# A change to a kernel

A Trainium2 kernel in raw Bass. Each change is traced through the code before it is run; then its result is given, and at the end why.

## The inputs

From the reference program:

~~~python
D_MODEL = 1024
BATCH = 1
SEQ = 256
DEPTH = 2
N_MIXERS = 4
RMS_EPS = 1e-6
LN_EPS = 1e-5
NEG_INF = -1e30
BIG = 1e9
D_FF = -(-8 * D_MODEL // (3 * 256)) * 256
CONV_WIDTH = 31
NSA_HEAD_DIM = 64
NSA_HEADS = D_MODEL // NSA_HEAD_DIM
NSA_KV_GROUPS = 4
NSA_CMP_BLOCK = 32
NSA_CMP_STRIDE = 16
NSA_SLC_BLOCK = 64
NSA_TOP_N = 16
NSA_LOCAL_BLOCKS = 2
NSA_WINDOW = 512
NSA_Q_CHUNK = 32
NSA_PROJ = NSA_HEADS * NSA_HEAD_DIM + 6 * NSA_KV_GROUPS * NSA_HEAD_DIM + 3 * NSA_HEADS
ROPE_THETA = 500000.0
ROPE_DIMS = NSA_HEAD_DIM // 4
S5_GROUP = 16
S5_STATE = 64
S5_N_GROUPS = D_MODEL // S5_GROUP
POOL_WINDOWS = (2, 4, 8, 16)
POOL_GROUP = D_MODEL // len(POOL_WINDOWS)
N_A_LAYERS = DEPTH // 2
N_B_LAYERS = DEPTH - N_A_LAYERS
N_META = 16
EPS = 1e-6
NEG_INF_2 = -1e30
D_FF_2 = 2816
GLA_HEADS = 4
GLA_DK = D_MODEL // 2 // GLA_HEADS
GLA_DV = D_MODEL // GLA_HEADS
GLA_QK = GLA_HEADS * GLA_DK
GLA_V = GLA_HEADS * GLA_DV
GLA_RANK = 16
GLA_TAU = 16.0
CHUNK = 64
N_Q_HEADS = 16
def setup_inputs(seed=0):
    out = dict(first_inputs(seed))
    for name, value in second_inputs(seed + 1).items():
        if name != "x":
            out[name + "_2"] = value
    return out
def setup_inputs(seed=0):
    import zlib
    import numpy as np
    out = dict(_drawn_inputs(seed))
    spreads = {}
    factors = {'nsa_q_gain': 8.0,
     'nsa_k_gain': 8.0,
     'nsa_cmp_pos': 6.304,
     'nsa_cmp_b1': 5.514,
     'gla_norm_2': 14.813,
     'kv_norm_2': 14.544,
     'swa_sinks_2': 48.154}
    for name, (base, spread) in spreads.items():
        noise = np.random.default_rng([zlib.crc32(name.encode()), seed]).standard_normal(out[name].shape)
        drawn = base * np.exp(spread * noise) if base else spread * noise
        out[name] = __import__('jax').numpy.asarray(drawn.astype(out[name].dtype))
    for name, factor in factors.items():
        out[name] = (out[name] * factor).astype(out[name].dtype)
    return out
~~~

## The kernel

This version passes the check below. Parts that the changes do not touch are left out, as marked.

~~~python
from contextlib import ExitStack
import numpy as np_
import concourse.bass as bass
from concourse import mybir
ALU = mybir.AluOpType
ACT = mybir.ActivationFunctionType
AX = mybir.AxisListType
F32 = mybir.dt.float32
F32R = mybir.dt.float32r
I32 = mybir.dt.int32
P = 128
D = 1024
KD = D // P
SEQ = 256
META = 16
L = SEQ + META
# ... lines 17 to 33 left out
STAGES = [("conv_in", 16), ("conv_out", 8), ("ffn0_a", FFN_A), ("ffn0_b", FFN_B),
# ... lines 35 to 38 left out
          ("ffn4_a", FFN_A), ("ffn4_b", FFN_B), ("swa_q", 8), ("swa_out", 8),
          ("ffn5_a", FFN_A), ("ffn5_b", FFN_B)]
BASE, TILE, SIZE = {}, {}, {}
HALVES = TILES = 0
for _name, _n in STAGES:
    BASE[_name], TILE[_name], SIZE[_name] = HALVES, TILES, _n
# ... lines 45 to 59 left out
POST_GAIN = {u: COL["g2"] + 48 * (n // 3) + 8 * (1 + 2 * (n % 3)) for n, u in enumerate(range(5, 11))}
# ... lines 61 to 67 left out
class Chain:
    def __init__(self, eng, sem):
        self.eng, self.sem, self.n, self.i, self.per, self.at = eng, sem, 0, None, 0, 0
    def __call__(self, ins):
        self.n += 1
        ins.then_inc(self.sem, 1)
        self.eng.wait_ge(self.sem, self.n if self.i is None else self.n + self.i * self.per)
# ... lines 75 to 77 left out
    def leave(self, rounds):
        if self.i is not None:
# ... lines 80 to 87 left out
def build(nc, a, out, upto):
    with ExitStack() as ctx:
        def sb(name, shape, dt=F32):
            return ctx.enter_context(nc.sbuf_tensor(name, shape, dt))
        def sem(name):
            return ctx.enter_context(nc.semaphore(name))
        x = sb("x", [P, KD, L])
        xh, xl = sb("xh", [P, KD, L], F32R), sb("xl", [P, KD, L], F32R)
        sq = sb("sq", [P, KD, L])
        y = sb("y", [P, KD, L])
        sumsq, root, rx, ry = sb("sumsq", [P, L]), sb("root", [P, L]), sb("rx", [P, L]), sb("ry", [P, L])
# ... lines 99 to 108 left out
        ones, ones4 = sb("ones", [P, P]), sb("ones4", [P, P])
        eps = sb("eps", [P, 5])
        sqrt_set = sb("sqrt_set", [P, 1])
        tok_root, tok_inv = sb("tok_root", [P, 3]), sb("tok_inv", [P, 3])
        scr = sb("scr", [P, SCRATCH])
        acc = [ctx.enter_context(nc.psum_tensor(f"acc{i}", [P, 512], F32)) for i in range(4)]
        stat = ctx.enter_context(nc.psum_tensor("stat", [P, 512], F32))
        mix = [ctx.enter_context(nc.psum_tensor(f"mix{i}", [P, 512], F32)) for i in range(3)]
# ... lines 117 to 119 left out
        w_hi, w_lo, used, acc_used = sem("w_hi"), sem("w_lo"), sem("used"), sem("acc_used")
        x_new, x_sum = sem("x_new"), sem("x_sum")
        x_hi, x_lo = sem("x_hi"), sem("x_lo")
        sq_new, sum_ok, mean_ok, root_ok, rms_ok = (sem(n) for n in ("sq_new", "sum_ok", "mean_ok", "root_ok", "rms_ok"))
# ... lines 124 to 132 left out
        def c0(u):
            return 0 if 4 <= u <= 7 else META
        def cg(u):
            return max(c0(u), c0(u + 1))
        def norm_of(u, post=False):
            return u if u < 5 else 5 + 2 * (u - 5) + (not post)
        def bank(name, t):
            if name.startswith("ffn") and name.endswith("_a"):
                return (mix + acc)[t % 7]
            if name == "gla_r":
                return mix[t % 2]
            if name in ("nsa_kv", "nsa_gate"):
# ... lines 145 to 151 stand in the diff
            for _t in range(_n // KF_PARTS if _name.endswith("_b") else _n):
                _bank = [b is bank(_name, _t) for b in mix + acc].index(True)
                free_at.append(_last.get(_bank, 0))
                _last[_bank] = TILE[_name] + _t + 1
        def bank_free(pe, name, t):
            if free_at[TILE[name] + t]:
                pe.wait_ge(acc_used, free_at[TILE[name] + t])
        def stream_new(eng, u, k):
            if u < 5:
                eng.wait_ge(x_new, 8 * (u - 1) + k + 1)
            else:
                eng.wait_ge(x_sum, len(GROUPS) * (u - 5) + [n for n, (f, e) in enumerate(GROUPS) if f <= k < e][0] + 1)
        def token_blocks(c):
            return [(META, P), (META + P, P)] + ([] if c else [(0, META)])
        SPREAD = 240
        def spread(c):
            return stat[:, SPREAD + c:SPREAD + L]
        def halved(v):
            return v in [norm_of(u, True) for u in (5, 7, 8, 10)]
# ... lines 171 to 183 left out
        def conv_pe(pe, gemm, begin, opening):
            def still(n):
                for _ in range(n):
                    nc.tensor.matmul(mix[2][:, 0:P], ones[:], ident[:], start=True, stop=True)
            begin(0, ("conv_in", 0), ("conv_in", 1))
            for j in range(KD + 2):
                if 0 < j < KD:
                    gemm("conv_in", xh, xl, META, None, first=2 * j, last=2 * j + 2)
                if 0 < j <= KD:
# ... lines 193 to 196 left out
                    for n in range(PE_TAPS):
                        s = CONV - PE_TAPS + n
                        ins = nc.tensor.matmul(mix[1 + j % 2][:, 0:SEQ], cdiag[:, j % 2, n, :], cu[:, j - 1, s:s + SEQ],
                                               start=(n == 0), stop=(n == PE_TAPS - 1))
                    ins.then_inc(c_pe, 1)
                if j >= 2:
# ... lines 203 to 205 left out
                    ins = nc.tensor.matmul(mix[0][:, 0:SEQ], ones[:], cv[:, j - 2, :], start=(j == 2), stop=(j == KD + 1))
            ins.then_inc(c_mu, 1)
            still(10)
            for j in range(KD):
                pe.wait_ge(c_sq, j + 1)
                for b in range(2):
                    s = META + P * b
                    ins = nc.tensor.matmul((stat, mix[1])[b][:, 0:1], sq[:, j, s:s + P], ones[:, 0:1], start=(j == 0), stop=(j == KD - 1))
# ... lines 214 to 216 left out
            for b in range(2):
                s = SPREAD + META + P * b
                ins = nc.tensor.matmul(stat[:, s:s + P], tok_inv[:, b:b + 1].to_broadcast([P, P]), ident[:], start=True, stop=True)
            ins.then_inc(tok_spread, 1)
            still(6)
            opening([("conv_out", t) for t in range(4)], hh, hl, META, (m_hi, 0), (m_lo, 0))
# ... lines 223 to 231 left out
        def conv_act(act, step, ahead, residual):
# ... lines 233 to 257 left out
            act.wait_ge(mean_ok, 1)
            nc.scalar.activation(root[:, 0:1], eps[:, 0:1], ACT.Sqrt)
            for j in range(KD):
                act.wait_ge(c_d, j + 1)
                nc.scalar.activation(sq[:, j, META:], cv[:, j, :], ACT.Square).then_inc(c_sq, 1)
            act.wait_ge(c_var, 1)
            for b in range(2):
                ins = nc.scalar.activation(tok_root[:, b:b + 1], (stat, mix[1])[b][:, 0:1], ACT.Sqrt, bias=eps[:, 2:3])
# ... lines 266 to 273 left out
        def conv_dve(dve, step, ahead, tail):
# ... lines 275 to 286 left out
            for j in range(KD):
# ... lines 288 to 291 left out
                nc.vector.tensor_tensor(tg[:, j % 2, META:], bank("conv_in", 2 * j + 1)[:, 0:SEQ], rx[:, META:], ALU.mult).then_inc(c_g, 1)
                dve.wait_ge(c_g, j + 1)
                dve.sem_inc(acc_used, 2)
# ... lines 295 to 318 left out
            for j in range(KD):
                nc.vector.tensor_tensor(cv[:, j, :], cv[:, j, :], mix[0][:, 0:SEQ], ALU.subtract).then_inc(c_d, 1)
# ... lines 321 to 323 left out
            nc.vector.reciprocal(tok_inv[:, 0:2], tok_root[:, 0:2]).then_inc(tok_rec, 1)
# ... lines 325 to 337 left out
        ident, rot, bones, rowmask = sb("ident", [P, P]), sb("rot", [P, P]), sb("bones", [P, P]), sb("rowmask", [P, 4])
        cosT, sinT = sb("cosT", [P, SEQ + L]), sb("sinT", [P, SEQ + L])
# ... lines 340 to 380 left out
        def tables_signed(dve):
            dve.wait_ge(tab_ok, 4)
            nc.vector.tensor_scalar(sinT[:], sinT[:], col("rope_sign"), None, ALU.mult).then_inc(tab_ok, 1)
        def tables_act(act):
            act.wait_ge(tab_ok, 2)
            nc.scalar.activation(sinT[:], tang, ACT.Sin).then_inc(tab_ok, 1)
# ... lines 387 to 429 left out
        n_w, n_a, n_v, n_gate, n_sig, n_sq, n_mean, n_root, n_rec, n_perm, n_bc, n_used = (
            sem("n_" + s) for s in ("w", "a", "v", "gate", "sig", "sq", "mean", "root", "rec", "perm", "bc", "used"))
# ... lines 432 to 489 left out
        def nsa_pool_late(pool, step):
            pool.wait_ge(used, last("ffn0_b"))
            for g in range(4):
                pool.tensor_scalar(nrotg[:, g, :], rot[:], col("k_gain", g) if g < 3 else col("q_gain"), None, ALU.mult).then_inc(n_late, 1)
# ... lines 494 to 509 left out
        def nsa_pe(pe, gemm, begin, opening):
# ... lines 511 to 559 left out
            for t in range(2, 12):
                gemm("nsa_kv", xh, xl, META, None, first=t, last=t + 1)
                if t == 3:
                    pe.wait_ge(n_late, 9)
                    pe.wait_ge(root_ok, norm_of(2) + 1)
# ... lines 565 to 567 left out
                if t in VALUE_PARTS:
                    pe.wait_ge(n_w, 32)
                    pe.wait_ge(n_v, 2)
                    pe.wait_ge(acc_used, TILE["nsa_kv"])
# ... lines 572 to 614 left out
            pe.wait_ge(acc_used, TILE["nsa_q"] + 8)
            small("p", 13)
            mean(13)
            def scores(p):
                for n in (2 * p, 2 * p + 1):
                    if n >= 4:
                        pe.wait_ge(n_min, n - 3)
                    elif n == 3:
                        pe.wait_ge(n_csub, 2)
                for qt in range(2):
                    for n in (2 * p, 2 * p + 1):
                        j, h, b = UNITS[n]
                        pe.wait_ge(n_q, j + 1)
                        ins = nc.tensor.matmul(score_bank(n)[:, P * qt:P * qt + P * (qt + 1)], nq[DH * h:DH * h + DH, j, P * qt:P * qt + P],
                                               nk[DH * h:DH * h + DH, 2 + 2 * b + j // 4, 0:P * (qt + 1)], start=True, stop=True)
                        if qt:
                            ins.then_inc(n_s, 1)
            def turned(n):
# ... lines 633 to 642 left out
                if n < 8:
                    h, t, qt = n // 4, n // 2 % 2, n % 2
# ... lines 645 to 686 left out
        def nsa_act(act, step, ahead, residual):
# ... lines 688 to 692 left out
            def rooted(g):
                act.wait_ge(n_mean, (6, 14)[g])
                if g == 0:
                    nc.scalar.activation(nroot, mix[0][0:16, 0:SEQ], ACT.Sqrt, scale=1.0, bias=eps[0:16, 0:1]).then_inc(n_root, 1)
                else:
                    nc.scalar.activation(nqroot, mix[0][:, 0:32], ACT.Sqrt, scale=64.0, bias=eps[:, 4:5]).then_inc(n_root, 1)
# ... lines 699 to 781 left out
        def attn_hi(act, j, o, count, idx=1):
            act.wait_ge(o, count)
            nc.scalar.activation(hh[:, j, META:], mix[j % 2][:, 0:SEQ], ACT.Copy).then_inc(m_hi, 1)
        def attn_lo(dve, j, idx=1):
            dve.wait_ge(m_hi, 8 * idx + j + 1)
            nc.vector.tensor_tensor(hl[:, j, META:], mix[j % 2][:, 0:SEQ], hh[:, j, META:].bitcast(F32), ALU.subtract).then_inc(m_lo, 1)
        def nsa_dve(dve, step, ahead, tail):
            def tile(m):
                return nk[:, m, :] if m < 6 else nq[:, m - 6, :]
            def rotated(m, part=None):
                n, v = SMALL.index(("p", m)), tile(m)
                dve.wait_ge(n_perm, m + 1)
                if part != 1:
                    nc.vector.tensor_tensor(nt, small_bank("p", m)[:, 0:SEQ], sinT[:, 0:SEQ], ALU.mult).then_inc(n_used, 1)
# ... lines 796 to 810 left out
            def inverse(g):
                dve.wait_ge(n_root, g + 1)
                if g == 0:
                    nc.vector.reciprocal(nr[:, 0, :], nroot).then_inc(n_rec, 1)
# ... lines 815 to 830 left out
            for m in range(12):
# ... lines 832 to 841 left out
                dve.sem_inc(acc_used, 1)
# ... lines 843 to 846 left out
            nc.vector.tensor_tensor(tg[:, 0, META:], bank("nsa_gate", 0)[:, 0:SEQ], rx[:, META:], ALU.mult).then_inc(n_gate, 1)
            dve.wait_ge(n_gate, 1)
            dve.sem_inc(acc_used, 1)
            ahead(BASE["nsa_gate"])
            inverse(0)
            for m in range(KD):
                dve.wait_ge(used, BASE["nsa_q"] + m + 1)
                dve.wait_ge(mean_ok, 3)
# ... lines 855 to 857 left out
                dve.sem_inc(acc_used, 1)
# ... lines 859 to 981 left out
        g_sq, g_root, g_inv, g_hi, g_lo, g_ya, g_yd, g_t, g_f = (sem("g_" + s) for s in ("sq", "root", "inv", "hi", "lo", "ya", "yd", "t", "f"))
# ... lines 983 to 994 left out
        def gla_pe(pe, gemm, begin, opening):
# ... lines 996 to 1027 left out
            pe.wait_ge(acc_used, TILE["gla_r"])
# ... lines 1029 to 1090 left out
            pe.wait_ge(acc_used, TILE["gla_out"])
# ... lines 1092 to 1098 left out
        def gla_act(act, step, ahead, residual):
# ... lines 1100 to 1102 left out
            for n, (s, w) in enumerate(TOK):
                nc.scalar.activation(ge[0:w, n, :], mix[n][0:w, :], ACT.Abs).then_inc(g_e, 1)
# ... lines 1105 to 1131 left out
            for i in range(6):
# ... lines 1133 to 1135 left out
                nc.scalar.activation(gv[0:w, n, 512 * e:512 * e + 512], mix[i % 3][0:w, :], ACT.Copy).then_inc(g_vc, 1)
            for n in range(3):
                act.wait_ge(g_kt, n + 1)
                w = TOK[n][1]
                nc.scalar.activation(gkt[0:w, n, :], mix[n][0:w, :], ACT.Copy).then_inc(g_kc, 1)
# ... lines 1141 to 1159 left out
            def swish(m):
                act.wait_ge(g_r, m + 1)
                nc.scalar.activation(sq[:, m, :], sq[:, m, :], ACT.Silu).then_inc(g_rs, 1)
# ... lines 1163 to 1196 left out
        def gla_dve(dve, step, ahead, tail):
            def evac(name, m, out_, signal, count, scale=None):
# ... lines 1199 to 1207 left out
                dve.sem_inc(acc_used, 1)
# ... lines 1209 to 1215 left out
            for m in range(4):
                if m:
                    n, w = m - 1, TOK[m - 1][1]
                    dve.wait_ge(g_ln, n + 1)
                    nc.vector.scalar_tensor_tensor(gls[0:w, n, :], mix[n][0:w, :], 0.0, ge[0:w, n, :], ALU.min, ALU.subtract).then_inc(g_ls, 1)
# ... lines 1221 to 1245 left out
            dve.wait_ge(mean_ok, norm_of(5) + 1)
            dve.wait_ge(g_dec, 1)
            def masked(n):
# ... lines 1249 to 1254 left out
                nc.vector.copy_predicated(gatt[rows, n % 2, :, 0:w], mask,
                                          acc[0][rows, 0:256].rearrange("p (h t) -> p h t", h=4)[:, :, 0:w]).then_inc(g_attc, 1)
# ... lines 1257 to 1268 left out
            def inverse(n):
                w = TOK[n][1]
                dve.wait_ge(g_root, n + 1)
                nc.vector.reciprocal(ginv[0:w, n, :], grms[0:w, n, :]).then_inc(g_inv, 1)
# ... lines 1273 to 1281 left out
            def gated(n):
                s, w = TOK[n]
                for half in range(2):
                    dve.wait_ge(g_t, 2 * n + half + 1)
                    for odd in range(2):
                        k = slice(4 * half + odd, 4 * half + 4, 2)
                        src = acc[half][:, :].rearrange("p (i t) -> p i t", i=4)[:, odd:4:2, 0:w]
                        ins = nc.vector.scalar_tensor_tensor(y[:, k, s:s + w], src, col("gla_norm", odd), sq[:, k, s:s + w], ALU.mult, ALU.mult)
# ... lines 1290 to 1299 left out
            def gate(m):
                evac("gla_r", m, sq[:, m, :], g_r, m + 1)
# ... lines 1302 to 1341 left out
        smask = area(416)
        snk = area(16)
        sstat = area(32)
        snt = area(272)
        sS = area(1664).rearrange("p (b n) -> p b n", b=4)
# ... lines 1347 to 1349 left out
        sq_q = y[:, :, META:]
        kv_hi, kv_lo, s_kv, s_q, s_perm, s_k, s_tr, s_v, s_mask, s_nk = (
            sem("s_" + n) for n in ("kvhi", "kvlo", "kv", "q", "perm", "k", "tr", "v", "mask", "nk"))
        s_turn, s_kp, s_kk, s_pm = sem("s_turn"), sem("s_kp"), sem("s_kk"), sem("s_pm")
# ... lines 1354 to 1357 left out
        def swa_pool(pool, step):
            pool.wait_ge(m_lo, 24)
            step(pool.memset(smask, 0.0))
            for s in (META, 144 + META + P):
                v = smask[:, s:s + P]
                pool.affine_select(out=v, in_=v, compare_op=ALU.is_ge, fill=BIG, base=0, pattern=[[-1, P]], channel_multiplier=1).then_inc(s_mask, 1)
            v = smask[:, 144 + META:144 + META + P]
            pool.affine_select(out=v, in_=v, compare_op=ALU.is_gt, fill=BIG, base=0, pattern=[[1, P]], channel_multiplier=-1).then_inc(s_mask, 1)
        def kv_pe(pe, gemm, opening, mean):
            opening([("kv", t) for t in range(4)], hh, hl, 0, (kv_hi, 0), (kv_lo, 0), norm=7)
# ... lines 1368 to 1372 left out
        def kv_dve(dve, ahead):
            for m in range(4):
                b = BASE["kv"] + m
                dve.wait_ge(used, b + 1)
                nc.vector.tensor_tensor((sk, svt)[m // 2][:, m % 2, :], bank("kv", m)[:, 0:L], rx[:], ALU.mult).then_inc(s_kv, 1)
                dve.wait_ge(s_kv, m + 1)
                dve.sem_inc(acc_used, 1)
                ahead(b)
        def kv_turned(pe, i):
            if i == 0:
                pe.wait_ge(s_kv, 4)
                pe.wait_ge(root_ok, norm_of(7) + 1)
                for kt in range(2):
                    for t in range(2):
                        ins = nc.tensor.transpose(stat[:, 256 * kt + P * t:256 * kt + P * t + P], svt[:, t, META + P * kt:META + P * kt + P], ident[:])
                ins.then_inc(s_tr, 1)
            elif i == 1:
                pe.wait_ge(s_v, 1)
                for h in range(2):
                    for t in range(2):
                        if h == 0:
                            ins = nc.tensor.transpose(stat[0:META, P * t:P * t + P], svt[:, t, 0:META], ident[:])
                        else:
                            ins = nc.tensor.matmul(stat[32:32 + META, P * t:P * t + P], svt[:, t, 0:META], ident[:], start=True, stop=True)
                ins.then_inc(s_tr, 1)
            else:
# ... lines 1399 to 1401 left out
                else:
                    pe.wait_ge(s_kk, m)
                nc.tensor.matmul(stat[:, 0:L], rot[:], sk[:, m, :], start=True, stop=True).then_inc(s_kp, 1)
        def kv_values(act, i):
            act.wait_ge(s_tr, i + 1)
            if i == 0:
                nc.scalar.activation(sv[:, 0:2, :].rearrange("p a n -> p (a n)"), stat[:, :], ACT.Copy).then_inc(s_v, 1)
            else:
                for h in range(2):
                    nc.scalar.activation(sv[32 * h:32 * h + META, 2, :], stat[32 * h:32 * h + META, 0:256], ACT.Copy).then_inc(s_v, 1)
        def kv_keys(dve, step, m):
            dve.wait_ge(s_kp, m + 1)
            step(nc.vector.tensor_tensor(snt[:, 0:L], stat[:, 0:L], sinT[:, SEQ:], ALU.mult))
# ... lines 1415 to 1428 stand in the diff
                    pe.wait_ge(s_min, 2 * p)
                for qt, (c, e, q) in enumerate(SQ):
                    for h in range(2):
                        ins = nc.tensor.matmul(acc[h][:, c:c + e], sq_q[DH * h:DH * h + DH, p, q:q + P], sk[DH * h:DH * h + DH, p // 4, 0:e],
                                               start=True, stop=True)
                        if qt:
                            ins.then_inc(s_s, 1)
            def turned(p):
                pe.wait_ge(s_p, p + 1)
                for h in range(2):
# ... lines 1439 to 1441 left out
                    for d, s in ((0, META), (P, 144 + META), (2 * P, 144 + META + P)):
                        ins = nc.tensor.transpose(acc[2 + h][:, d:d + P], sP[:, n % 4, s:s + P], ident[:])
# ... lines 1444 to 1446 left out
                for h in range(2):
                    for qt in range(2):
                        v = sP[:, (2 * p + h) % 4, 144 * qt:144 * qt + META]
                        if h == 0:
                            ins = nc.tensor.transpose(stat[0:META, P * qt:P * qt + P], v, ident[:])
                        else:
                            ins = nc.tensor.matmul(stat[32:32 + META, P * qt:P * qt + P], v, ident[:], start=True, stop=True)
                ins.then_inc(s_pm, 1)
            def values(p):
                if p >= 2:
                    pe.wait_ge(m_lo, 24 + p - 1)
                for part in range(3):
                    for h in range(2):
                        n, g = 2 * p + h, 2 * (p // 4) + h
                        w = slice(DH * g, DH * g + DH)
                        dst = mix[p % 2][DH * h:DH * h + DH]
                        if part == 0:
                            pe.wait_ge(s_ptc, n + 1)
                            nc.tensor.matmul(dst[:, 0:SEQ], sv[:, 0, w], sPT[:, n % 4, 0:SEQ], start=True, stop=False)
                        elif part == 1:
                            nc.tensor.matmul(dst[:, P:SEQ], sv[:, 1, w], sPT[:, n % 4, SEQ:SEQ + P], start=False, stop=False)
                        else:
# ... lines 1469 to 1481 stand in the diff
                    values(p - 1)
                if p + 2 < KD:
                    scores(p + 2)
                if p + 3 < KD:
                    perm(p + 3)
                if p < KD:
                    turned(p)
                if p + 4 < KD:
                    pe.wait_ge(s_turn, p + 4)
                    gemm("swa_q", xh, xl, META, None, first=p + 4, last=p + 5)
            gemm("swa_out", hh, hl, META, (m_lo, 24))
        def swa_act(act, step, ahead, residual):
            nc.scalar.activation(sqrt_set[:], eps[:, 0:1], ACT.Exp)
            for m in range(3):
                ahead(BASE["swa_q"] + m)
            def exps(n):
# ... lines 1498 to 1502 left out
                for qt, (c, e, q) in enumerate(SQ):
                    nc.scalar.activation(sP[:, n % 4, c:c + e], sS[:, n % 4, c:c + e], ACT.Exp, scale=-1.0, bias=sstat[:, b + qt:b + qt + 1],
                                         accum_out=sstat[:, 8 + b + qt:9 + b + qt]).then_inc(s_exp, 1)
# ... lines 1506 to 1508 left out
            for p in range(KD):
# ... lines 1510 to 1512 left out
                for n in (2 * p, 2 * p + 1):
# ... lines 1514 to 1516 left out
                    nc.scalar.activation(sPT[:, n % 4, :], acc[2 + n % 2][:, 0:384], ACT.Copy).then_inc(s_ptc, 1)
                if p + 3 < KD:
                    ahead(BASE["swa_q"] + p + 3)
                if p:
                    attn_hi(act, p - 1, s_o, 2 * p)
            attn_hi(act, KD - 1, s_o, 2 * KD)
            nc.scalar.activation(sqrt_set[:], eps[:, 0:1], ACT.Sqrt)
            for m in range(KD):
                residual(9, m, "swa_out")
# ... lines 1526 to 1539 stand in the diff
                dve.wait_ge(s_turn, t + 1)
                nc.vector.tensor_tensor(v, v, snt[:, 0:SEQ], ALU.add).then_inc(s_k, 1)
            def least(n):
                dve.wait_ge(s_s, n + 1)
                if n >= 4:
# ... lines 1545 to 1551 stand in the diff
                b = 2 * (2 * p % 4)
                dve.wait_ge(s_es, 2 * p + 2)
                tot = sstat[:, 24 + b:28 + b]
                if p >= 2:
                    dve.wait_ge(s_p, p - 1)
                step(nc.vector.tensor_tensor(tot, sstat[:, 8 + b:12 + b], sstat[:, 16 + b:20 + b], ALU.add))
                step(nc.vector.reciprocal(tot, tot))
                for qt, (c, e, q) in enumerate(SQ):
                    v = sP[:, 2 * p % 4:2 * p % 4 + 2, c:c + e]
# ... lines 1561 to 1583 stand in the diff
                if 3 < t < KD:
                    query(t)
                normal(p)
                if t < KD:
                    sines(t)
                if p + 2 < KD:
                    least(2 * p + 4)
                    least(2 * p + 5)
                if t < KD:
                    rotated(t)
# ... lines 1594 to 1598 left out
                nc.vector.tensor_copy(sPM[0:32 + META, p % 2, :], stat[0:32 + META, 0:SEQ]).then_inc(s_pmc, 1)
                if t < KD:
                    ahead(BASE["swa_q"] + t)
# ... lines 1602 to 1623 left out
        def _(pool):
            step = Chain(pool, pool_step)
            pool.memset(ones[:], 1.0 / D).then_inc(const_ok, 1)
            pool.memset(ones4[:], 4.0 / D).then_inc(const_ok, 1)
            for n, v in enumerate((1e-6, 4e-6, 1e-5, HALF_PI, 64e-6)):
                pool.memset(eps[:, n:n + 1], v).then_inc(const_ok, 1)
            tables_pool(pool, step)
            def norm_sum(v, c):
                pool.wait_ge(sq_new, 8 * v + 2)
                if v:
                    pool.wait_ge(mean_ok, v)
                step(pool.tensor_tensor(sumsq[:, c:], sq[:, 0, c:], sq[:, 1, c:], ALU.add))
                for k in range(2, KD - 1):
                    pool.wait_ge(sq_new, 8 * v + k + 1)
                    ins = pool.tensor_tensor(sumsq[:, c:], sumsq[:, c:], sq[:, k, c:], ALU.add)
# ... lines 1639 to 1641 left out
            for u in range(0, upto + 1):
                if u in mixers.get("pool", {}):
                    mixers["pool"][u](pool, step)
                if u >= 5:
                    norm_sum(norm_of(u, True), c0(u))
                elif u < upto:
                    norm_sum(norm_of(u), c0(u))
# ... lines 1649 to 1651 left out
        def _(pe):
            pe.wait_ge(const_ok, 7)
            def half(h, name, t, part, hi, lo, c, kt, wait):
# ... lines 1655 to 1658 left out
                for k in ks:
# ... lines 1660 to 1662 left out
                    if name in SIDE_BY_SIDE:
                        nc.tensor.matmul(bank(name, t)[:, 0:2 * SEQ], wh[:, h.slot, w], hx[:, :, k, META:], start=(k == 0), stop=False)
                        ins = nc.tensor.matmul(bank(name, t)[:, 0:SEQ], wl[:, h.slot, w], hh[:, k, META:], start=False, stop=(k == kt - 1))
                        continue
                    for w_part, v_part in ((wh, hi), (wh, lo), (wl, hi)):
                        ins = nc.tensor.matmul(bank(name, t)[:, 0:L - c], w_part[:, h.slot, w], v_part[:, k, c:],
                                               start=(k == 0 and w_part is wh and v_part is hi),
                                               stop=(k == kt - 1 and w_part is wl))
                ins.then_inc(used, 1)
            def gemm(name, hi, lo, c, wait, kt=KD, first=0, last=None):
                parts = -(-kt // KD)
                last = SIZE[name] // parts if last is None else last
                for t in range(first, last):
# ... lines 1676 to 1682 stand in the diff
                        nc.tensor.matmul(bank(name, t)[:, 0:L - c], w_part[:, slot, k * P:(k + 1) * P], hi[:, k, c:],
                                         start=(k == 0 and w_part is wh), stop=False)
                for k in range(KD):
                    pe.wait_ge(hi_ok[0], hi_ok[1] + k + 1)
                    for name, t in group[:3]:
                        if k == 0:
                            pe.wait_ge(w_lo, BASE[name] + t + 1)
                            bank_free(pe, name, t)
                        high(name, t, k)
                for name, t in group[3:]:
                    pe.wait_ge(w_lo, BASE[name] + t + 1)
                    bank_free(pe, name, t)
                    for k in range(KD):
# ... lines 1696 to 1709 stand in the diff
                    pe.wait_ge(sq_new, 8 * v + k + 1)
                    ins = nc.tensor.matmul(stat[:, 0:L - c], ones[:], sq[:, k, c:], start=(k == 0), stop=(k == KD - 1))
                ins.then_inc(mean_ok, 1)
            def mean(v, c):
                pe.wait_ge(sum_ok, v + 1)
                if v:
                    pe.wait_ge(root_ok, v)
                nc.tensor.matmul(stat[:, 0:L - c], ones[:], sumsq[:, c:], start=True, stop=False)
                pe.wait_ge(sq_new, 8 * v + KD)
                nc.tensor.matmul(stat[:, 0:L - c], ones[:], sq[:, KD - 1, c:], start=False, stop=True).then_inc(mean_ok, 1)
            def mean_by_token(v, c):
                pe.wait_ge(sum_ok, 5 + (v - 5) // 2 + 1)
                pe.wait_ge(root_ok, v)
                mean_of = (ones4 if halved(v) else ones)[:, 0:1]
                for b, (s, w) in enumerate(token_blocks(c)):
                    nc.tensor.matmul(stat[:, b:b + 1], sumsq[:, s:s + P], mean_of, start=True, stop=False)
                    pe.wait_ge(sq_new, 8 * v + KD)
                    ins = nc.tensor.matmul(stat[:, b:b + 1], sq[:, KD - 1, s:s + P], mean_of, start=False, stop=True)
                ins.then_inc(mean_ok, 1)
            def spread_factors(n, c):
                pe.wait_ge(tok_rec, n + 2)
                for b, (s, w) in enumerate(token_blocks(c)):
                    ins = nc.tensor.matmul(stat[:, SPREAD + s:SPREAD + s + w], tok_inv[:, b:b + 1].to_broadcast([P, P]), ident[:, 0:w],
                                           start=True, stop=True)
                ins.then_inc(tok_spread, 1)
            def opening_by_tile(pair, c, lo_ok):
# ... lines 1736 to 1738 left out
                for k in range(KD):
                    pe.wait_ge(lo_ok[0], lo_ok[1] + k + 1)
                    w = slice(k * P, (k + 1) * P)
                    for name, t in pair:
                        slot = (BASE[name] + t) % RING
                        for w_part, v_part in ((wh, xh), (wh, xl), (wl, xh)):
                            ins = nc.tensor.matmul(bank(name, t)[:, 0:L - c], w_part[:, slot, w], v_part[:, k, c:],
                                                   start=(k == 0 and w_part is wh and v_part is xh),
                                                   stop=(k == KD - 1 and w_part is wl))
                        if k == KD - 1:
                            ins.then_inc(used, 1)
            def turn(n):
                for _ in range(n):
                    nc.tensor.matmul(mix[0][:, 0:P], ones[:], ident[:], start=True, stop=True)
            def begin(u, *group):
                if u < 5:
                    opening_by_tile(group if u else group[:1], cg(u), (x_lo, 8 * u))
                    mean(norm_of(u), c0(u))
                    if u == 0:
                        opening_by_tile(group[1:], cg(u), (x_lo, 0))
                else:
                    opening(group, xh, xl, cg(u), (x_hi, 8 * u), (x_lo, 8 * u), norm=u)
            for u in range(0, upto):
                f = FFN_AFTER.get(u)
                if u == 7:
                    kv_pe(pe, gemm, opening, mean)
                    gemm("ffn4_a", xh, xl, cg(u), (x_lo, 8 * u), last=4)
                    for i in range(4):
                        kv_turned(pe, i)
                        gemm("ffn4_a", xh, xl, cg(u), None, first=4 + 8 * i, last=12 + 8 * i)
                    gemm("ffn4_a", xh, xl, cg(u), None, first=36)
                elif f is not None:
                    group = [(f"ffn{f}_a", t) for t in range(2 if u < 5 else 4)]
                    begin(u, *group)
                    gemm(f"ffn{f}_a", xh, xl, cg(u), None, first=len(group))
                else:
                    mixers["pe"][u](pe, gemm, begin, opening)
                if f is not None:
                    gemm(f"ffn{f}_b", hh, hl, cg(u), (f_lo, KF * f), KF)
                if u + 1 >= 5:
                    turn(3)
                    mean_by_token(norm_of(u + 1, True), c0(u + 1))
                    turn(3)
                    spread_factors(u - 4, c0(u + 1))
# ... lines 1783 to 1785 left out
        def _(act):
# ... lines 1787 to 1790 left out
            def ahead(b):
                if b + AHEAD < HALVES:
                    split(Half(b + AHEAD))
            def high_x(u, k):
                c = c0(u)
# ... lines 1796 to 1799 left out
                nc.scalar.activation(xh[:, k, c:], x[:, k, c:], ACT.Copy, scale=col(NEXT_GAIN[u], k)).then_inc(x_hi, 1)
            def x_parts(u, k):
                high_x(u, k)
                squares(x, norm_of(u), k, c0(u))
            def squares(src, v, k, c):
                if v:
                    act.wait_ge(mean_ok, v)
                nc.scalar.activation(sq[:, k, c:], src[:, k, c:], ACT.Square).then_inc(sq_new, 1)
            def ffn(f, u):
# ... lines 1809 to 1814 left out
                def two(i, first):
                    for t in range(2):
# ... lines 1817 to 1821 left out
                        elif not first:
# ... lines 1823 to 1837 left out
            def rooted(v, c):
                act.wait_ge(mean_ok, v + 1)
                if v:
                    act.wait_ge(rms_ok, v)
                nc.scalar.activation(root[:, c:], stat[:, 0:L - c], ACT.Sqrt, bias=eps[:, 0:1]).then_inc(root_ok, 1)
            def rooted_by_token(v, c):
                n = len(token_blocks(c))
                act.wait_ge(mean_ok, v + 1)
                act.wait_ge(rms_ok, v)
                nc.scalar.activation(tok_root[:, 0:n], stat[:, 0:n], ACT.Sqrt,
                                     bias=eps[:, 1:2] if halved(v) else eps[:, 0:1]).then_inc(root_ok, 1)
            def residual(u, m, name):
# ... lines 1850 to 1854 left out
                else:
                    act.wait_ge(used, b + 1)
                    act.wait_ge(mean_ok, norm_of(u, True))
                    nc.scalar.activation(sq[:, m, c0(u):], bank(name, m)[:, 0:L - c0(u)], ACT.Square).then_inc(sq_new, 1)
                    if m < KD - 1:
                        ahead(b)
                if m == KD - 1:
                    if u >= 5:
                        rooted_by_token(norm_of(u, True), c0(u))
# ... lines 1864 to 1867 left out
                    if u >= 5 and u < upto:
                        for k in range(KD):
                            high_x(u, k)
                            if k % 2:
                                squares(x, norm_of(u), k // 2, c0(u))
                        for k in range(KD // 2, KD):
                            squares(x, norm_of(u), k, c0(u))
# ... lines 1875 to 1882 left out
            split(Half(0))
            act.wait_ge(in_gain, 16)
            for k in range(5):
                x_parts(0, k)
            split(Half(1))
            for k in range(5, KD):
                x_parts(0, k)
            split(Half(2))
            act.wait_ge(in_par, 16)
            act.wait_ge(shape_ok, 1)
# ... lines 1893 to 1899 stand in the diff
                f = FFN_AFTER.get(u)
                if f is not None:
                    ffn(f, u)
                else:
                    mixers["act"][u](act, step, ahead, residual)
        @block.vector
        def _(dve):
            step = Chain(dve, dve_step)
            def split(h):
# ... lines 1909 to 1911 left out
            def ahead(b):
                if b + AHEAD < HALVES:
                    split(Half(b + AHEAD))
            def low_x(u, k):
                if u < upto:
                    c = c0(u)
                    dve.wait_ge(x_hi, 8 * u + k + 1)
                    nc.vector.scalar_tensor_tensor(xl[:, k, c:], x[:, k, c:], col(NEXT_GAIN[u], k),
                                                   xh[:, k, c:].bitcast(F32), ALU.mult, ALU.subtract).then_inc(x_lo, 1)
            def rms(v, c, dst):
                dve.wait_ge(root_ok, v + 1)
                nc.vector.reciprocal(dst[:, c:], root[:, c:]).then_inc(rms_ok, 1)
                dve.wait_ge(rms_ok, v + 1)
            def post_norm(u, b):
                c = c0(u)
                n = len(token_blocks(c))
                v = norm_of(u, True)
                dve.wait_ge(root_ok, v + 1)
                nc.vector.reciprocal(tok_inv[:, 0:n], tok_root[:, 0:n]).then_inc(tok_rec, 1)
                dve.wait_ge(tok_spread, u - 3)
                dve.sem_inc(rms_ok, 1)
# ... lines 1933 to 1957 left out
            def ffn(f, u):
# ... lines 1959 to 1964 left out
                def two(i, first):
                    for t in range(2):
# ... lines 1967 to 1969 left out
                        nc.vector.tensor_tensor(tg[:, t, c:], bank(name, 4 * i + 2 * t)[:, 0:L - c], rx[:, c:], ALU.mult).then_inc(f_g, 1)
                        dve.wait_ge(f_g, n)
                        dve.sem_inc(acc_used, 1)
# ... lines 1973 to 1975 left out
                        elif not first:
                            low_h(i - 1, 1)
                        dve.wait_ge(used, b + 2)
                        nc.vector.tensor_tensor(tu[:, t, c:], bank(name, 4 * i + 2 * t + 1)[:, 0:L - c], rx[:, c:],
                                                ALU.mult).then_inc(acc_used, 1)
                        dve.wait_ge(acc_used, TILE[name] + 4 * i + 2 * t + 2)
# ... lines 1982 to 1999 left out
            def tail(u, m, name, b):
                dve.wait_ge(used, b + 1)
                c = c0(u)
                if u < 5:
                    if name in SIDE_BY_SIDE:
                        step(nc.vector.tensor_tensor(x[:, m, META:], x[:, m, META:], bank(name, m)[:, SEQ:2 * SEQ], ALU.add))
                    nc.vector.tensor_tensor(x[:, m, META:], x[:, m, META:], bank(name, m)[:, 0:SEQ], ALU.add).then_inc(x_new, 1)
                    dve.wait_ge(x_new, 8 * (u - 1) + m + 1)
                else:
                    dve.wait_ge(sq_new, 8 * norm_of(u, True) + m + 1)
                    nc.vector.tensor_scalar(y[:, m, c:], bank(name, m)[:, 0:L - c], col(POST_GAIN[u], m), None, ALU.mult).then_inc(y_new, 1)
                    dve.wait_ge(y_new, 8 * (u - 5) + m + 1)
                dve.sem_inc(acc_used, 1)
# ... lines 2013 to 2019 left out
                    else:
                        ahead(b)
            split(Half(0))
            dve.wait_ge(in_gain, 16)
            for k in range(5):
                low_x(0, k)
            split(Half(1))
            for k in range(5, KD):
                low_x(0, k)
# ... lines 2029 to 2035 stand in the diff
                if f is not None:
                    ffn(f, u)
                else:
                    mixers["dve"][u](dve, step, ahead, tail)
def _tiles(w):
    import numpy as np
    w = np.asarray(w)
    n = w.shape[1]
    pad = -n % P
# ... lines 2045 to 2059 left out
def kernel(**t):
# ... lines 2061 to 2069 left out
    by_name = {
# ... lines 2071 to 2075 left out
        "kv": _tiles(t["w_kv_2"]), "swa_q": _tiles(t["swa_w_q_2"][0][:, hcols]), "swa_out": _tiles(t["swa_w_out_2"][0][hcols]),
# ... lines 2077 to 2118 left out
~~~

## The check

Each version is built for the chip and then run in the instruction-level simulator with its race detector on. The run must end, and the outputs must be finite and agree with the reference within bounds. A version can fail by a data race, a semaphore race, a deadlock, NaN or inf, wrong values, a read of memory that it has not written, or a refusal by the build. The simulator fills memory that was never written with NaN and refuses most reads of bytes that still belong to an earlier tile. The race detector takes semaphore waits and drains, with what follows from them, as order. Queue order serves between TensorE's matmuls and transposes, except in the row-tile case below; on another engine it does not order a compute instruction's write after an earlier compute instruction's read, whatever the distance. It also counts as data races, when nothing orders them, two engines on one PSUM bank and 32-partition quadrant, reads included; two matmuls from different row tiles of one tiling mode into one bank and quadrant; and two Pool instructions in which different Q7 cores both read or both write the same 16 partitions, the cores being counted from each operand's start partition. A wait on an engine's compute instruction covers its earlier compute instructions. Most reads of SBUF or PSUM bytes last written under another tensor's name are refused, padding included.

## Change 1, to the kernel above

~~~diff
--- before.py
+++ after.py
@@ -145,7 +145,9 @@
                 return acc[t % 3]
             if name == "nsa_q":
                 return acc[(t + 1) % 2]
-            return mix[2] if name == "swa_q" and t >= 3 else acc[(TILE[name] + t) % 4]
+            if name == "swa_q" and t >= 2:
+                return mix[0] if t == 2 else mix[2]
+            return acc[(TILE[name] + t) % 4]
         free_at = []
         _last = {}
         for _name, _n in STAGES:
@@ -1415,14 +1417,24 @@
             step(nc.vector.tensor_tensor(sk[:, m, :], sk[:, m, :], cosT[:, SEQ:], ALU.mult))
             nc.vector.tensor_tensor(sk[:, m, :], sk[:, m, :], snt[:, 0:L], ALU.add).then_inc(s_kk, 1)
         def turn_bank(t):
-            return (mix[1], mix[0], mix[1])[t] if t < 3 else mix[2]
+            return (mix[1] if t < 3 else mix[2])[:, 0:SEQ]
         def swa_pe(pe, gemm, begin, opening):
-            begin(8, ("swa_q", 0), ("swa_q", 1), ("swa_q", 2), ("swa_q", 3))
+            def query_means(b):
+                v = norm_of(8)
+                if b == 0:
+                    pe.wait_ge(root_ok, v)
+                s, w = token_blocks(META)[b]
+                for k in range(KD):
+                    if b == 0:
+                        pe.wait_ge(sq_new, 8 * v + k + 1)
+                    ins = nc.tensor.matmul(stat[:, b:b + 1], sq[:, k, s:s + w], ones[:, 0:1], start=(k == 0), stop=(k == KD - 1))
+                if b == 1:
+                    ins.then_inc(mean_ok, 1)
             def perm(t):
                 pe.wait_ge(s_q, t + 1)
-                if t == 2:
-                    pe.wait_ge(s_turn, 1)
-                nc.tensor.matmul(turn_bank(t)[:, 0:SEQ], rot[:], sq_q[:, t, :], start=True, stop=True).then_inc(s_perm, 1)
+                if t in (1, 2):
+                    pe.wait_ge(s_turn, t)
+                nc.tensor.matmul(turn_bank(t), rot[:], sq_q[:, t, :], start=True, stop=True).then_inc(s_perm, 1)
             def scores(p):
                 pe.wait_ge(s_k, p + 1)
                 if p:
@@ -1469,13 +1481,21 @@
                             pe.wait_ge(s_pmc, p + 1)
                             r = slice(32 * h, 32 * h + META)
                             nc.tensor.matmul(dst[:, 0:SEQ], sv[r, 2, w], sPM[r, p % 2, :], start=False, stop=True).then_inc(s_o, 1)
-            perm(0)
-            perm(1)
+            def behind(n):
+                if n == 1:
+                    query_means(0)
+                    perm(0)
+                    query_means(1)
+                    perm(1)
+                    pe.wait_ge(acc_used, TILE["swa_q"] + 2)
+                    pe.wait_ge(s_kk, 2)
+                    scores(0)
+                elif n == 2:
+                    perm(2)
+                elif n == 3:
+                    scores(1)
+            opening([("swa_q", t) for t in range(4)], xh, xl, META, (x_hi, 64), (x_lo, 64), behind=behind)
             pe.wait_ge(acc_used, TILE["swa_q"] + 3)
-            pe.wait_ge(s_kk, 2)
-            scores(0)
-            perm(2)
-            scores(1)
             pe.wait_ge(root_ok, norm_of(8) + 1)
             for p in range(KD + 1):
                 if p:
@@ -1526,14 +1546,14 @@
         def swa_dve(dve, step, ahead, tail):
             def query(t):
                 dve.wait_ge(used, BASE["swa_q"] + t + 1)
-                nc.vector.scalar_tensor_tensor(sq_q[:, t, :], bank("swa_q", t)[:, 0:SEQ], -0.125, rx[:, META:], ALU.mult, ALU.mult).then_inc(s_q, 1)
+                nc.vector.tensor_scalar(sq_q[:, t, :], bank("swa_q", t)[:, 0:SEQ], -0.125, None, ALU.mult).then_inc(s_q, 1)
                 dve.wait_ge(s_q, t + 1)
                 dve.sem_inc(acc_used, 1)
             def sines(t):
                 dve.wait_ge(s_perm, t + 1)
                 if t:
                     dve.wait_ge(s_k, t)
-                nc.vector.tensor_tensor(snt[:, 0:SEQ], turn_bank(t)[:, 0:SEQ], sinT[:, SEQ + META:], ALU.mult).then_inc(s_turn, 1)
+                nc.vector.tensor_tensor(snt[:, 0:SEQ], turn_bank(t), sinT[:, SEQ + META:], ALU.mult).then_inc(s_turn, 1)
             def rotated(t):
                 v = sq_q[:, t, :]
                 step(nc.vector.tensor_tensor(v, v, cosT[:, SEQ + META:], ALU.mult))
@@ -1545,7 +1565,7 @@
                     dve.wait_ge(s_es, n - 3)
                 b = 2 * (n % 4)
                 for qt, (c, e, q) in enumerate(SQ):
-                    ins = nc.vector.tensor_tensor_reduce(sS[:, n % 4, c:c + e], acc[n % 2][:, c:c + e], smask[:, c:c + e], 1.0,
+                    ins = nc.vector.tensor_tensor_reduce(sS[:, n % 4, c:c + e], acc[n % 2][:, c:c + e], smask[:, c:c + e], tok_inv[:, qt:qt + 1],
                                                          snk[:, n:n + 1], ALU.add, ALU.min, sstat[:, b + qt:b + qt + 1])
                 ins.then_inc(s_min, 1)
             def normal(p):
@@ -1561,23 +1581,28 @@
                     ins = nc.vector.tensor_tensor(v, v, tot.rearrange("p (h q) -> p h q", h=2)[:, :, qt:qt + 1].to_broadcast([P, 2, e]), ALU.mult)
                 ins.then_inc(s_p, 1)
             nc.vector.tensor_scalar(snk, par[:, COL["sinks"]:COL["sinks"] + 16], -1.0, None, ALU.mult).then_inc(s_nk, 1)
-            for t in range(3):
-                query(t)
+            query(0)
+            query(1)
             sines(0)
             rotated(0)
-            query(3)
             sines(1)
             rotated(1)
-            ahead(BASE["swa_q"])
+            v = norm_of(8)
+            dve.wait_ge(root_ok, v + 1)
+            nc.vector.reciprocal(tok_inv[:, 0:2], tok_root[:, 0:2]).then_inc(rms_ok, 1)
+            dve.wait_ge(rms_ok, v + 1)
             dve.wait_ge(s_nk, 1)
             dve.wait_ge(s_mask, 3)
             least(0)
             least(1)
+            query(2)
             sines(2)
             rotated(2)
-            ahead(BASE["swa_q"] + 1)
+            query(3)
+            ahead(BASE["swa_q"])
             least(2)
             least(3)
+            ahead(BASE["swa_q"] + 1)
             ahead(BASE["swa_q"] + 2)
             for p in range(KD):
                 t = p + 3
@@ -1676,7 +1701,7 @@
                     for part in range(parts):
                         half(Half(BASE[name] + t * parts + part), name, t, part, hi, lo, c, kt,
                              wait if t == 0 else None)
-            def opening(group, hi, lo, c, hi_ok, lo_ok, norm=None):
+            def opening(group, hi, lo, c, hi_ok, lo_ok, norm=None, behind=None):
                 def high(name, t, k):
                     slot = (BASE[name] + t) % RING
                     for w_part in (wh, wl):
@@ -1696,14 +1721,16 @@
                         high(name, t, k)
                 if norm is not None:
                     mean_of_squares(norm_of(norm), c0(norm))
-                for name, t in group:
+                for n, (name, t) in enumerate(group):
                     slot = (BASE[name] + t) % RING
                     for k in range(KD):
-                        if (name, t) == group[0]:
+                        if n == 0:
                             pe.wait_ge(lo_ok[0], lo_ok[1] + k + 1)
                         ins = nc.tensor.matmul(bank(name, t)[:, 0:L - c], wh[:, slot, k * P:(k + 1) * P], lo[:, k, c:],
                                                start=False, stop=(k == KD - 1))
                     ins.then_inc(used, 1)
+                    if behind is not None:
+                        behind(n)
             def mean_of_squares(v, c):
                 pe.wait_ge(root_ok, v)
                 for k in range(KD):
@@ -1893,7 +1920,10 @@
             diagonals(act, 0, 0, PE_TAPS // 2)
             split(Half(3))
             for u in range(0, upto):
-                rooted(norm_of(u), c0(u))
+                if u == 8:
+                    rooted_by_token(norm_of(u), c0(u))
+                else:
+                    rooted(norm_of(u), c0(u))
                 if u == 7:
                     for m in range(4):
                         ahead(BASE["kv"] + m)
@@ -2029,7 +2059,8 @@
             split(Half(2))
             split(Half(3))
             for u in range(0, upto):
-                rms(norm_of(u), c0(u), rx)
+                if u != 8:
+                    rms(norm_of(u), c0(u), rx)
                 if u == 7:
                     kv_dve(dve, ahead)
                 f = FFN_AFTER.get(u)
~~~

### Trace

1. Hunks in order.
- `bank`: `swa_q` t=2 moves to `mix[0]`; t=0,1 stay in `acc[(TILE+t)%4]`; t>=3 stays in `mix[2]`.
- `turn_bank`: t<3 all use `mix[1]`, later ones `mix[2]`. `begin(8, ...)` goes. `query_means` writes `stat[:, 0:2]` and increments `mean_ok` once. `perm` waits `s_turn` for t=1,2.
- `behind` places means, `perm` and `scores` inside `opening`.
- `query` drops `rx`; `least` takes `tok_inv[:, qt:qt+1]` as the scale.
- The DVE prologue is reordered, with a reciprocal into `tok_inv` and `rms_ok`.
- `opening` gains `behind`. ACT uses `rooted_by_token` at u=8; DVE skips `rms` there.

2. Algebra. Scores have query tokens on partitions, and `rot`, `cosT` and `sinT` act linearly per token, so a per-token factor commutes with them. Block qt=0 covers tokens META..META+127, which is `token_blocks(META)[0]`; qt=1 matches block 1. The mask is 0 or 1e30, so multiplying it by a positive inverse keeps it huge, whether the scale falls before or after the add. `snk` enters as the initial value of the min and stays unscaled. The exact order of scale and add inside `tensor_tensor_reduce` is not printed, and the Trainium skill does not say; both readings give the right value. A [P,1] pointer operand for a Vector scalar is a form the VectorE page describes. Whether this builder call takes one in that place is not shown.

3. The mean. `norm_of(8)` = 5+6+1 = 12. `query_means(0)` waits `root_ok` 12, then `sq_new` 97..104. The stationary operand is `sq[:, k, s:s+128]`, the moving one `ones[:, 0:1]`, the output [128,1] with 1/D. Block 1 starts with `start=True`, which clears written-bits of the stat bank (the PSUM page); column 0 is already complete and its data stays. `mean_ok` reaches 13 at block 1, and matmuls complete in order, so block 0 is covered. `halved(12)`: the list is 5, 9, 11, 15, so the bias is 1e-6, as `rooted` had. `c0(8)` = META gives n=2.

4. Does DVE still read `stat` spread columns when `query_means` writes that bank? `opening` waits `hi_ok` 64+8 in its k loop before any `behind`, and those x parts follow the x sums, which come behind the multiplications that read the spread. The bank is idle. ACT then reads `stat[:, 0:2]`; the next PE write to `stat` is in `turned`, behind `pe.wait_ge(root_ok, norm_of(8) + 1)`. Ordered.

5. Are open groups disturbed in `behind(1)`? At that point t=2 (`mix[0]`) and t=3 (`mix[2]`) hold high products without their low part. The calls write `stat`, `mix[1]`, `acc[0]` and `acc[1]`. None is an open bank, so no start flag clears their bits. Groups t=0 and t=1 are closed, and `scores(0)` waits `acc_used` TILE+2, which is the end of `query(1)` reading. That cumulative count also covers earlier stages in the acc banks, whichever residue TILE has.

6. `mix[0]` for t=2: `bank_free` takes the last listed stage there. `turn(3)` writes it beforehand, on PE alone in queue order with full row tiles. `query(2)` reads it; `values(0)` writes it at p=1, after `pe.wait_ge(acc_used, TILE["swa_q"] + 3)`. `mix[1]`: `perm(1)` waits `s_turn` 1, `perm(2)` waits `s_turn` 2, so each sines read precedes the next write. `values(1)` runs at p=2, after the `s_turn` 4 wait at p=0. `mix[2]`: `perm(3)` waits `s_q` 4, and tile 4 follows `s_turn` 4. Each has a wait.

7. Liveness, first trips.
- PE: low t0, used+1; low t1, used+2; means(0); `perm(0)` needs `s_q` 1.
- DVE: `query(0)` and `query(1)` need only used, then `sines(0)` needs `s_perm` 1. `perm(1)` needs `s_turn` 1, given by `sines(0)`.
- ACT: `rooted_by_token` needs `mean_ok` 13, issued before `perm(1)`, and `rms_ok` 12 from the preceding post norm.
- DVE: `sines(1)` needs `s_perm` 2; `rotated(1)`; then `root_ok` 13.
- PE: `scores(0)` needs `s_k` 1 and `s_kk` 2, the latter from u=7.
- DVE: `least(0)` and `least(1)` need `s_s` 1, 2; then `query(2)` needs used+3.
- PE: low t2, `perm(2)` needs `s_q` 3 and `s_turn` 2; low t3, used+4; `scores(1)` needs `s_k` 2 and `s_min` 2.
- DVE: `sines(2)`, `query(3)`, `ahead(BASE)`, `least(2)`, `least(3)`. No n>=4, so no `s_es` wait.
No cycle appears.

8. Could the later DVE `ahead` calls starve ACT? ACT does its three `ahead` calls before `exps`, and DVE reaches all of its own without needing an exp result, since `least(0..3)` carry no such wait. The body of `split` is left out. The opening's own four halves were needed before any of these calls in the old version too, and that order is unchanged.

9. Buffers of the new data. `tok_root` is written by ACT after `rms_ok` 12, which `post_norm` raises behind `tok_spread`, itself behind the old reciprocal. `tok_inv` is rewritten after the PE spread read, since DVE waited `tok_spread`. `least` reads it after `dve.wait_ge(rms_ok, v + 1)`, so the same-engine read after write has its wait. The next writer, the following `post_norm`, comes after DVE has waited on ACT and PE work that follows the last `least`. `tok_rec` is not touched, so `spread_factors` counts hold.

10. Removed `rms` waits. Formerly DVE waited `root_ok` 13 before `snk` and `query`. Does `query(0)` now overwrite `y` while the x sum still reads it? Its `used` wait follows the PE opening, which waited all eight `x_hi`, and those follow the sums. That orders it. `snk` is written earlier than before; its neighbour `snt` in the same scratch is already used at u=7, so earlier tenants look finished, though the area offsets are not printed. `sq` is next overwritten in `residual(9)`, behind `mean_ok` 13. `rx` has no printed reader in the new swa code, and later norms rewrite it.

11. Weighing. No printed line gives a race, a cycle or a value error. The riskiest new access is `scores(0)` and the means running inside an unfinished opening; bank separation in `bank` and `pe.wait_ge(acc_used, TILE["swa_q"] + 2)` close it. What remains is the pointer operand as scale of `tensor_tensor_reduce`, and the unseen `split`. The forecast is a pass.

Verdict before the run: it passes the check (chance of passing: 83 in 100).

### Result

The version passed the check. It also gave the right result on a Trainium2 chip.

## Why change 1 passed

A near version failed with a data race:

~~~text
PsumBankConflict: PSUM bank conflict (core 0): DVE READ(mix1) and the earlier PE WRITE(mix1) both use PSUM bank 6, partitions 0-31, and nothing orders them: the earlier instruction is PE instruction #10607 and engine DVE is only synchronized with PE instructions through #10606.
Prior Instruction I-13618 :  PE Matmult wait:S[s_q]>=2 out=[dt.float32@mix1_set+256:[[512, 128], [1, 256]]] in=[dt.float32@y_set+288:[[2176, 128], [1, 256]], dt.float32@rot_set:[[128, 128], [1, 128]]] start_tensor_calc=True stop_tensor_calc=True tile_size=(128, 128) tile_position=(0, 0)  update:S[s_perm]++1
[cut]
~~~

From that version to this one:

~~~diff
--- before.py
+++ after.py
@@ -1418,5 +1418,5 @@
             nc.vector.tensor_tensor(sk[:, m, :], sk[:, m, :], snt[:, 0:L], ALU.add).then_inc(s_kk, 1)
         def turn_bank(t):
-            return (mix[1][:, 0:SEQ], mix[1][:, SEQ:2 * SEQ], mix[1][:, 0:SEQ])[t] if t < 3 else mix[2][:, 0:SEQ]
+            return (mix[1] if t < 3 else mix[2])[:, 0:SEQ]
         def swa_pe(pe, gemm, begin, opening):
             def query_means(b):
@@ -1433,6 +1433,6 @@
             def perm(t):
                 pe.wait_ge(s_q, t + 1)
-                if t == 2:
-                    pe.wait_ge(s_turn, 1)
+                if t in (1, 2):
+                    pe.wait_ge(s_turn, t)
                 nc.tensor.matmul(turn_bank(t), rot[:], sq_q[:, t, :], start=True, stop=True).then_inc(s_perm, 1)
             def scores(p):
@@ -1486,6 +1486,6 @@
                     query_means(0)
                     perm(0)
+                    query_means(1)
                     perm(1)
-                    query_means(1)
                     pe.wait_ge(acc_used, TILE["swa_q"] + 2)
                     pe.wait_ge(s_kk, 2)
~~~

The easiest break is the shared bank `mix[1]`. `turn_bank` now gives it to turns 0, 1 and 2, so each `perm` on PE must follow the previous `sines` read on DVE. `if t in (1, 2): pe.wait_ge(s_turn, t)` keeps it right: `perm(1)` waits for `sines(0)`, `perm(2)` for `sines(1)`, since each `sines` increments `s_turn`.

The near version put turn 1 in the other columns, `mix[1][:, SEQ:2 * SEQ]`, and waited only for `t == 2`. Its message names PE #10607, which waits `s_q` >= 2, writes mix1+256 and increments `s_perm`: that is `perm(1)`. The DVE read of mix1, synchronized only through #10606, is likely `sines(0)`, which waits only for `s_perm` 1. Disjoint columns do not help. The check counts two engines on one bank and 32-partition quadrant, and the PSUM skill page says a different address there still collides. The old wait of 1 at `perm(2)` was no second fault: `perm(2)` also waits `s_q` 3, and `query(2)`, which raises it, follows `sines(1)` on DVE.

In the kernel before the change, turn 1 lay in `mix[0]`, so `perm(1)` and `sines(0)` used different banks, and `perm(2)` returned to `mix[1]` after `s_turn` 1.

The waits add no cycle: `sines(0)` needs only `perm(0)`.

The trace in hindsight. The forecast was right. Step 6 decided it, with "`perm(1)` waits `s_turn` 1, `perm(2)` waits `s_turn` 2, so each sines read precedes the next write". Step 11 ranked the unfinished opening as riskiest, while the near version broke at the place step 6 closed. Step 4's order after the x sums, step 8's `split` and step 10's scratch neighbours rested on left-out lines. Step 2 left open the pointer operand as scale of `tensor_tensor_reduce`; the pass settles that the build accepts it, and the right result on the chip settles its use there.

To carry over. When successive PE results are moved into one PSUM bank and 32-partition quadrant, check that each PE write is ordered with the other engine's read of the previous result, as here by a wait for that read, even where the columns differ.
